# Two-layer trunk of SSD, RWKV, block attention, cross-attention and feed-forward

A Trainium2 kernel in Tile, and a series of changes to it. Each change is traced through the code, then its result is given.

The kernel runs 256 tokens of width 1024 through a recurrent mixing block (an SSD scan and an RWKV delta-rule solve), attention, cross-attention and feed-forward blocks with layer norms. `wload` loads weights on the SP queue and splits them into float32r high and low parts, TensorE accumulates the products in PSUM, and ScalarE and VectorE move the results to SBUF. The RWKV part goes through four groups of four heads: `rwkv_pairs` prepares two head pairs over two chunks of 128 tokens, and `rwkv_solve` inverts the triangular blocks, carries the state `st` from the first chunk to the second, adds the output into `yv` and applies the group norm. Rotating slots in SBUF and PSUM pools are shared by tag, and the waits come from the tracked reads and writes of each tile. `abreast` adds issue-order edges so that matmuls on different halves of the array follow each other.

## The inputs

The reference program's inputs, by name, type and shape:

~~~text
x: float32 [1, 256, 1024]
mem: float32 [1, 256, 1024]
even_w_in: float32 [1, 1024, 5904]
ssd_conv_w: float32 [1, 4, 1536]
ssd_conv_b: float32 [1, 1536]
ssd_dt_bias: float32 [1, 16]
ssd_a_log: float32 [1, 16]
ssd_d: float32 [1, 16]
ssd_norm_g: float32 [1, 1024]
rwkv_mu: float32 [1, 3328]
rwkv_w0: float32 [1, 1024]
rwkv_w2: float32 [1, 64, 1024]
rwkv_a0: float32 [1, 1024]
rwkv_a2: float32 [1, 64, 1024]
rwkv_g2: float32 [1, 128, 1024]
rwkv_k_k: float32 [1, 1024]
rwkv_k_a: float32 [1, 1024]
rwkv_r_k: float32 [1, 16, 64]
rwkv_lnx_g: float32 [1, 1024]
rwkv_lnx_b: float32 [1, 1024]
even_w_out: float32 [1, 2048, 1024]
odd_w_qkv: float32 [1, 1024, 3072]
odd_w_out: float32 [1, 1024, 1024]
ln_mix_g: float32 [2, 1024]
ln_mix_b: float32 [2, 1024]
xa_wq: float32 [2, 1024, 1024]
xa_wkv: float32 [2, 1024, 2048]
xa_wo: float32 [2, 1024, 1024]
ln_xa_g: float32 [2, 1024]
ln_xa_b: float32 [2, 1024]
ffn_w13: float32 [2, 1024, 5632]
ffn_w2: float32 [2, 2816, 1024]
ln_ffn_g: float32 [2, 1024]
ln_ffn_b: float32 [2, 1024]
~~~

## The kernel

This version passes the check below. Parts that the changes do not touch are left out, as marked.

~~~python
from contextlib import ExitStack
import concourse.bass as bass
import concourse.tile as tile
from concourse import mybir
import concourse._compat as _compat
def _warn_once_fixed(msg, *args, **kwargs):
    kwargs.pop("level", None)
_compat.warn_once_per_call_stack = _warn_once_fixed
_compat.log.warn_once_per_call_stack = _warn_once_fixed
try:
    bass.log.warn_once_per_call_stack = _warn_once_fixed
except Exception:
    pass
F32 = mybir.dt.float32
FR = mybir.dt.float32r
BF = mybir.dt.bfloat16
U8 = mybir.dt.uint8
AF = mybir.ActivationFunctionType
OP = mybir.AluOpType
AX = mybir.AxisListType
PSUM = bass.MemoryType.PSUM
P = 128
S = 256
D = 1024
KT = D // P
HID = 2816
ALPHA = 4.0 ** 0.25
LN_EPS = 1e-5
RMS_EPS = 1e-5
LNX_EPS = 64e-5
EXPM05 = 0.6065306597126334
NEG = -1.0e30
C_Z, C_XBC, C_DT, C_RW = 0, 1024, 2560, 2576
WB = 5
def row_bcast(ap, n):
    return bass.AP(tensor=ap.tensor, offset=ap.offset, ap=[[0, P], [1, n]])
class Trunk:
    def __init__(self, ctx, tc, d, out, tap=None):
# ... lines 39 to 41 left out
        self.const = ec(tc.tile_pool(name="const", bufs=1))
        self.wraw = ec(tc.tile_pool(name="wraw", bufs=4))
        self.whi = ec(tc.tile_pool(name="whi", bufs=4))
        self.high = []
        self.more, self.wn = None, 0
        self.small = ec(tc.tile_pool(name="small", bufs=4))
        self.pj = ec(tc.tile_pool(name="pj", bufs=3, space=PSUM))
        self.s1 = ec(tc.tile_pool(name="s1", bufs=3, space=PSUM))
        self.s2 = ec(tc.tile_pool(name="s2", bufs=2, space=PSUM))
        self.consts()
        self.idle = self.s2.tile([P, P], F32, name="s2")
        self.warm(6, self.ones, self.ones)
    def consts(self):
        nc, c = self.nc, self.const
        self.jp = c.tile([P, P], F32, name="jp")
        nc.gpsimd.iota(self.jp, pattern=[[1, P]], base=0, channel_multiplier=-1,
                       allow_small_or_imprecise_dtypes=True)
        self.ident = c.tile([P, P], F32, name="ident")
        self.idi = nc.vector.tensor_scalar(self.ident, self.jp, 0.0, None, op0=OP.is_equal)
        self.tri = c.tile([P, P], F32, name="tri")
        nc.vector.tensor_scalar(self.tri, self.jp, 0.0, None, op0=OP.is_ge)
        self.ones = c.tile([P, P], F32, name="ones")
        nc.vector.memset(self.ones, 1.0)
        self.rmask = c.tile([P, 2, 2, P], U8, name="rmask")
# ... lines 66 to 68 left out
        self.pcol = c.tile([P, 1], F32, name="pcol")
        nc.gpsimd.iota(self.pcol, pattern=[[0, 1]], base=0, channel_multiplier=1,
                       allow_small_or_imprecise_dtypes=True)
        self.ctri = c.tile([P, P + 1], F32, name="ctri")
        half = c.tile([P, 4], F32, name="half")
        nc.vector.tensor_scalar(half[:, 0:1], self.pcol, 64.0, EXPM05, op0=OP.is_lt, op1=OP.mult)
        nc.vector.tensor_copy(self.ctri[:, 0:1], half[:, 0:1])
        nc.vector.tensor_scalar(self.ctri[:, 1:], self.tri, -EXPM05, half[:, 0:1], op0=OP.mult, op1=OP.add)
        self.sel2 = c.tile([P, 2], F32, name="sel2")
        nc.vector.tensor_scalar(self.sel2[:, 0:1], self.pcol, 64.0, None, op0=OP.is_lt)
        nc.vector.tensor_scalar(self.sel2[:, 1:2], self.pcol, 64.0, None, op0=OP.is_ge)
        self.hones = c.tile([P, P], F32, name="hones")
# ... lines 81 to 83 left out
        self.rem = c.tile([P, 5], F32, name="rem")
        for h in range(4):
            nc.vector.tensor_reduce(self.rem[:, h:h + 1], self.ident[:, h::4], axis=AX.X, op=OP.add)
        nc.vector.scalar_tensor_tensor(self.rem[:, 4:5], self.rem[:, 2:3], 2.0, self.rem[:, 1:2], op0=OP.mult, op1=OP.add)
        nc.vector.scalar_tensor_tensor(self.rem[:, 4:5], self.rem[:, 3:4], 3.0, self.rem[:, 4:5], op0=OP.mult, op1=OP.add)
        self.identb = c.tile([P, P], BF, name="identb")
        nc.vector.tensor_copy(self.identb, self.ident)
        self.negm = c.tile([P, 4, P], BF, name="negm")
        nc.vector.tensor_scalar(self.negm[:, 0], self.jp, 0.0, NEG, op0=OP.is_lt, op1=OP.mult)
        for j in range(1, 4):
            nc.vector.tensor_copy(self.negm[:, j], self.negm[:, 0])
        self.selb = c.tile([P, 16], BF, name="selb")
        nc.vector.tensor_add(self.selb, self.ident[:, :16], self.ident[:, 64:80])
        nc.vector.tensor_add(self.selb, self.selb, self.ident[:, 96:112])
        self.leps = c.tile([P, 1], F32, name="leps")
        nc.vector.memset(self.leps, LNX_EPS)
        self.mhalf = c.tile([P, 16], F32, name="mhalf")
        nc.vector.memset(self.mhalf, -0.5)
    def wload(self, w, k0, nk, c0, n, eng=None):
        nc = self.nc
        m = nk * n
        raw = self.wraw.tile([P, 1024], F32, name="wr")
        pool = self.whi
        if self.more is not None:
            self.wn = (self.wn + 1) % WB
            pool = self.whi if self.wn < 4 else self.more
        hi = pool.tile([P, 1024], FR, name="wh")
        lo = pool.tile([P, 1024], FR, name="wl")
        self.wdma = nc.sync.dma_start(
            raw[:, :m].rearrange("p (k n) -> p k n", k=nk),
            w[k0 * P:(k0 + nk) * P, c0:c0 + n].rearrange("(k p) n -> p k n", p=P))
        nc.scalar.copy(hi[:, :m], raw[:, :m])
        (eng or nc.vector).tensor_sub(lo[:, :m], raw[:, :m], hi[:, :m])
        return (hi[:, :m].rearrange("p (k n) -> p k n", k=nk),
                lo[:, :m].rearrange("p (k n) -> p k n", k=nk))
    def warm(self, n, a, b):
        for _ in range(n):
            self.nc.tensor.matmul(self.idle, a, b, start=True, stop=True)
    def abreast(self, products):
        last = None
        for f, a in products:
            if last is None:
                last = f(*a)
            else:
                with self.tc.issue_after(last.ins):
                    last = f(*a)
    def after_x(self):
        st = ExitStack()
        for i in self.last:
            st.enter_context(self.tc.issue_after(i.ins))
        return st
    def split(self, hi, lo, ps):
        return self.nc.scalar.copy(hi, ps), self.nc.vector.tensor_sub(lo, ps, hi)
    def proj_cols(self, w, c0, act):
        nc = self.nc
        ps = self.pj.tile([P, 2, S], F32, name="pj")
# ... lines 140 to 149 left out
    def proj_tok(self, w, r0, c0, act):
        nc = self.nc
        ps = self.pj.tile([P, 2, S], F32, name="pj")
# ... lines 153 to 162 left out
    def proj_rows(self, w, r0, cols, act, nt, hold=(0, 0), fill=(0, 0)):
# ... lines 164 to 166 left out
        for c, c0 in enumerate(cols):
            ps = [self.pj.tile([P, 512], F32, name="pj") for _ in range(2)]
            ws = {}
            def go(k2, t):
                hi, lo = ws[k2]
                ts = slice(t * P, (t + 1) * P)
                for j in range(2):
                    k = 2 * k2 + j
                    nc.tensor.matmul(ps[t], xh[:, k, ts], hi[:, j], start=k == 0, stop=False)
                    nc.tensor.matmul(ps[t], xh[:, k, ts], lo[:, j], start=False, stop=False)
                    nc.tensor.matmul(ps[t], xl[:, k, ts], hi[:, j], start=False, stop=k == nt - 1)
# ... lines 178 to 190 left out
    def fill(self, n):
        for _ in range(n):
            next(self.filler)
    def steps(self, w, r0, cols, act, done):
        xh, xl = act[:2]
        for c, c0 in enumerate(cols):
            ps = [self.pj.tile([P, 512], F32, name="pj") for _ in range(2)]
# ... lines 198 to 211 left out
    def transpose_tok(self, src, t, c, act, pool=None, name="s2"):
        nc = self.nc
        xh, xl = act[:2]
        tp = (pool or self.s2).tile([P, 4, P], F32, name=name)
        for j in range(4):
            nc.tensor.transpose(tp[:, j], src[:, j * P:(j + 1) * P], self.ident)
        b = slice(c * 4, (c + 1) * 4)
        ts = slice(t * P, (t + 1) * P)
        return self.split(xh[:, b, ts], xl[:, b, ts], tp)
    def act_tile(self, pool, name, nblk=KT, moving=False):
        n = nblk * 2 * S
        o = (40, 0)[pool in self.high] if moving else (0, 88)[pool in self.high]
        a = pool.tile([P, n + 128], FR, name=name)[:, o:o + n].rearrange("p (k h n) -> p k h n", k=nblk, h=2)
        return a[:, :, 0], a[:, :, 1], a
    def proj_wide(self, w, c0, act, pool, name, tmp):
# ... lines 227 to 229 left out
        for j in range(2):
            ps = pool.tile([P, 2, S], F32, name=name)
# ... lines 232 to 234 left out
                def high():
                    nc.tensor.matmul(ps, hi[:, k % 4, s], both[:, k], start=k == 0, stop=k == KT - 1)
                def low():
                    nc.tensor.matmul(ps[:, 0], lo[:, k % 4, s], xh[:, k], start=False, stop=False)
# ... lines 239 to 242 left out
            nc.vector.tensor_add(t, t, ps[:, 0])
    def rsqrt(self, out, v, mul, add):
        self.nc.vector.tensor_scalar(out, v, mul, add, op0=OP.mult, op1=OP.add)
        self.nc.gpsimd.tensor_tensor(out, out, self.mhalf[:, :out.shape[1]], op=OP.pow)
    def layer_norm(self, x, prod, g, b, act, pool, scale=ALPHA, out=None):
        nc = self.nc
        gb = pool.tile([P, D], F32, name="lng")
        bb = pool.tile([P, D], F32, name="lnb")
        nc.sync.dma_start(gb, row_bcast(g, D))
        nc.sync.dma_start(bb, row_bcast(b, D))
        st = self.small.tile([P, 2, 2, 6], F32, name="lnst")
        for t, c, ps in prod:
# ... lines 255 to 262 left out
            mv = self.small.tile([P, 2], F32, name="lnmv")
            rs = self.small.tile([P, 1], F32, name="lnrs")
# ... lines 265 to 275 left out
    def softmax_rows(self, pr, scores, n, scale, mask=None):
        nc = self.nc
        mx = self.small.tile([P, 1], F32, name="smx")
        nm = self.small.tile([P, 1], F32, name="snm")
        sm = self.small.tile([P, 1], F32, name="ssm")
        rc = self.small.tile([P, 1], F32, name="src")
# ... lines 282 to 292 left out
    def fillers(self, fs, ms, y, xmix):
# ... lines 294 to 299 left out
        for i in range(4):
            cs = slice(i * 256, (i + 1) * 256)
            m = ms.tile([P, 2, S], F32, name="ms")
# ... lines 303 to 310 left out
        for t in range(2):
            for c in range(2):
                m = ms.tile([P, 2, S], F32, name="ms").rearrange("p t n -> p (t n)")
# ... lines 314 to 317 left out
        for l in range(2):
            w = d["xa_wkv"][l]
            for i in range(4):
                m = [ms.tile([P, 2, S], F32, name="ms").bitcast(FR) for _ in range(2)]
# ... lines 322 to 325 left out
            for i in range(4):
                m = [ms.tile([P, 2, S], F32, name="ms").bitcast(FR) for _ in range(2)]
# ... lines 328 to 331 left out
    def xattn(self, layer, act, kt, v, outT):
        nc, d = self.nc, self.d
        with self.tc.tile_pool(name="xb", bufs=3) as xb:
            oh, ol = outT[:2]
            wq = d["xa_wq"][layer]
            q2 = [xb.tile([P, 4, S], FR, name="xq2" + n, bufs=1) for n in "hl"]
            for t, c, ps in self.proj_rows(wq, 0, (0,), act, KT, hold=(4,), fill=(1 - layer, 0)):
                m = xb.tile([P, 512], F32, name="xqm", bufs=2)
# ... lines 340 to 342 left out
            def triple(out, a, b, start, stop):
                for n, (i, j) in enumerate(((0, 0), (0, 1), (1, 0))):
                    nc.tensor.matmul(out, a(i), b(j), start=start and n == 0, stop=stop and n == 2)
            def query(h):
                qs.append([xb.tile([P, 2, S], FR, name="xq" + n, bufs=2) for n in "hl"])
                self.split(*qs[h], self.proj_cols(wq, h * 256, act))
            def scores(h):
                sc = self.s1.tile([P, 2, S], F32, name="s1")
                prs[h] = xb.tile([P, 2, S], F32, name="xpr")
                for t in range(2):
                    for k in range(2):
                        triple(sc[:, t], lambda i: qs[h][i][:, k, t * P:(t + 1) * P],
                               lambda j: kt[:, j, 2 * h + k], k == 0, k == 1)
                    self.softmax_rows(prs[h][:, t], sc[:, t], S, 1.0 / 16.0)
            def transposes(h):
                tp = self.s2.tile([P, 2, 2, P], F32, name="s2")
                for t in range(2):
                    for m in range(2):
                        nc.tensor.transpose(tp[:, m, t], prs[h][:, t, m * P:(m + 1) * P], self.ident)
                pts[h] = [xb.tile([P, 2, S], FR, name="xpT" + n, bufs=2) for n in "hl"]
                self.split(*(p.rearrange("p m n -> p (m n)") for p in pts[h]), tp.rearrange("p m t n -> p (m t n)"))
            def values(h):
                ov = self.s1.tile([P, 2, S], F32, name="s1")
                for j in range(2):
                    for m in range(2):
                        triple(ov[:, j], lambda i: v[:, i, m, (2 * h + j) * P:(2 * h + j + 1) * P],
                               lambda j: pts[h][j][:, m], m == 0, m == 1)
                self.split(oh[:, 2 * h:2 * h + 2], ol[:, 2 * h:2 * h + 2], ov)
# ... lines 371 to 373 left out
    def ffn(self, layer, act, hT):
        nc, d = self.nc, self.d
        w13, w2 = d["ffn_w13"][layer], d["ffn_w2"][layer]
        with self.tc.tile_pool(name="fb", bufs=3) as fb:
            gate = [fb.tile([P, 512], F32, name="ffr") for _ in range(2)]
# ... lines 379 to 384 left out
            for i in range(2, HID // 256):
                sg = fb.tile([P, 2, S], F32, name="ffg")
                su = fb.tile([P, 2, S], F32, name="ffu", bufs=2)
# ... lines 388 to 395 left out
    def moba(self, act, outT):
# ... lines 397 to 399 left out
        with self.tc.tile_pool(name="ma", bufs=1) as ma, self.tc.tile_pool(name="mb", bufs=3) as mb:
            cmask = ma.tile([P, 2 * P], F32, name="cmask")
# ... lines 402 to 404 left out
            v = ma.tile([P, 2, D], F32, name="mv")
            qT, kT, prs, pts = {}, {}, {}, {}
            def half(i, **k):
                for t, _, ps in self.proj_rows(w, 0, (2 * D + 512 * i,), act, KT, **k):
                    nc.scalar.copy(v[:, t, i * 512:(i + 1) * 512], ps)
            def query(i):
                qT[i] = mb.tile([P, 2, S], F32, name="mq")
                nc.scalar.copy(qT[i], self.proj_cols(w, i * 256, act))
            def key(i):
                kT[i] = mb.tile([P, 2, S], F32, name="mk")
                nc.scalar.copy(kT[i], self.proj_cols(w, D + i * 256, act))
            def scores(i):
                for j in range(2):
                    scs = [self.s1.tile([P, 512], F32, name="s1") for _ in range(2)]
                    def score(o, n, r):
                        rs = slice(64 * r, 64 * r + 64)
                        return nc.tensor.matmul(scs[r][:, o:o + n], qT[i][rs, j, o:o + P], kT[i][rs, j, :n],
                                                start=True, stop=True)
                    self.abreast([(score, (o, n, r)) for o, n in ((0, P), (P, S)) for r in (1, 0)])
                    for r, sc in enumerate(scs):
                        pr = prs[i, j, r] = mb.tile([P, 3 * P], F32, name="mpr", bufs=6)
                        self.softmax_rows(pr[:, :P], sc[:, :P], P, 0.125, cmask[:, P:])
                        self.softmax_rows(pr[:, P:], sc[:, P:3 * P], S, 0.125, cmask)
            def transposes(i):
                for j in range(2):
                    for r in range(2):
                        tp = self.s1.tile([P, 512], F32, name="s1")
                        for m in range(3):
                            nc.tensor.transpose(tp[:, m * P:(m + 1) * P], prs[i, j, r][:, m * P:(m + 1) * P], self.ident)
                        pts[i, j, r] = mb.tile([P, 3 * P], F32, name="mpT", bufs=6)
                        nc.scalar.copy(pts[i, j, r], tp[:, :3 * P])
            def values(i):
                ov = self.s2.tile([P, 2, S], F32, name="s2")
                for j in range(2):
                    def value(r, m, o, k, first, last):
                        h = 4 * i + 2 * j + r
                        return nc.tensor.matmul(ov[64 * r:64 * r + 64, j, o:o + P], v[:, m, 64 * h:64 * h + 64],
                                                pts[i, j, r][:, k:k + P], start=first, stop=last)
                    self.abreast([(value, (r,) + u) for u in ((0, 0, 0, True, True), (0, P, P, True, False), (1, P, S, False, True))
                                  for r in (1, 0)])
                self.split(oh[:, 2 * i:2 * i + 2], ol[:, 2 * i:2 * i + 2], ov)
# ... lines 446 to 450 left out
    def vector_rows(self, pool):
# ... lines 452 to 457 left out
        vr = pool.tile([P, P], F32, name="vr")
# ... lines 459 to 465 left out
    def vectors(self, vr):
        nc = self.nc
        self.vec = self.const.tile([P, P], F32, name="vec")
        tp = self.s2.tile([P, 512], F32, name="s2")
        nc.tensor.transpose(tp[:, :P], vr, self.ident)
        nc.scalar.copy(self.vec, tp[:, :P])
        self.omu = self.const.tile([P, 26], F32, name="omu")
        nc.vector.tensor_scalar(self.omu, self.vec[:, :26], -1.0, 1.0, op0=OP.mult, op1=OP.add)
        self.oka = self.const.tile([P, 8], F32, name="oka")
        k = self.vat["ka"]
        nc.vector.tensor_scalar(self.oka, self.vec[:, k:k + 8], -1.0, 1.0, op0=OP.mult, op1=OP.add)
    def v(self, n, b):
        k = self.vat[n] + b
        return self.vec[:, k:k + 1]
    def ssd_dt(self, act, pool, sd):
        nc, d = self.nc, self.d
        w = d["even_w_in"][0]
        self.da = da = pool.tile([P, 2, 2, 16], F32, name="da")
        self.acum = acum = pool.tile([P, 3, 16], F32, name="acum")
        self.dec = dec = pool.tile([P, 2, 16], F32, name="dec")
        self.nacum = pool.tile([P, 2, 16], F32, name="nacum")
        self.arow = arow = pool.tile([112, 2, P], BF, name="arow")
        da3 = sd.tile([P, 2, 112], F32, name="da3")
        nc.vector.memset(da3.rearrange("p c h -> p (c h)"), 0.0)
        dv = sd.tile([P, 2, 16], F32, name="dv")
# ... lines 491 to 493 left out
        pdt = self.pj.tile([P, S], F32, name="pj")
# ... lines 495 to 501 left out
        raw = sd.tile([16, S], F32, name="dtr")
# ... lines 503 to 507 left out
        tp = self.s2.tile([P, 2, 16], F32, name="s2")
        for c in range(2):
            nc.tensor.transpose(tp[:, c], raw[:, c * P:(c + 1) * P], self.ident[:16, :16])
        q = sd.tile([P, 4, 2, 16], F32, name="dtq")
# ... lines 512 to 533 left out
        ar = self.s2.tile([P, 2, P], F32, name="s2")
        for c in range(2):
            nc.tensor.matmul(ar[:112, c], da3[:, c], self.tri, start=True, stop=True)
        rest = sd.tile([112, 2, P], F32, name="rest")
# ... lines 538 to 542 left out
        ac = self.s2.tile([P, 48], F32, name="s2")
# ... lines 544 to 553 left out
    def ssd_scan(self, act, y, sa, sb, dt, fill):
# ... lines 555 to 557 left out
        drow = sa.tile([P, 16], F32, name="drow")
        nc.gpsimd.dma_start(drow, row_bcast(d["ssd_d"][0], 16))
        bc = sa.tile([P, 4, S], F32, name="bc")
        xdt = sa.tile([P, 2, D], F32, name="xdt")
        prev = sa.tile([P, 2, 512], F32, name="prev")
        cbm = sa.tile([P, 4, P], F32, name="cbm")
        bt = sa.tile([P, 2, P], F32, name="bt")
        def heads(a, n):
            return a.rearrange("p (h n) -> p h n", h=n)
        def bcast(a, n):
            return a.unsqueeze(2).to_broadcast([P, n, 64])
        units, pend = [(g, c, hh) for g in range(2) for c in range(2) for hh in range(2)], None
        for i in (4, 5, 0, 1, 2, 3):
# ... lines 571 to 573 left out
            cv = sb.tile([P, 2, S], F32, name="cv")
# ... lines 575 to 581 left out
            if i >= 4:
                nc.scalar.activation(bc[:, 2 * (i - 4):2 * (i - 4) + 2], cv, AF.Silu)
                if i == 5:
                    cb = self.s2.tile([P, 4, P], F32, name="s2")
# ... lines 586 to 591 left out
                    tp = self.s2.tile([P, 2, P], F32, name="s2")
# ... lines 593 to 597 left out
            tp = self.s2.tile([P, 2, 2, P], F32, name="s2")
# ... lines 599 to 607 left out
            if i % 2:
                g = i // 2
                xd = sb.tile([P, 512], F32, name="xd")
                nc.vector.tensor_mul(heads(xd, 8), heads(xdt[:, 0, g * 512:(g + 1) * 512], 8),
                                     bcast(dec[:, 0, 8 * g:8 * g + 8], 8))
                st = self.s2.tile([P, 512], F32, name="s2")
# ... lines 614 to 623 left out
    def ssd_decay(self, u, cbm, sb):
# ... lines 625 to 627 left out
        row = self.s2.tile([P, 4, P], F32, name="s2")
        m = sb.tile([P, 4, P], F32, name="m")
# ... lines 630 to 638 left out
    def ssd_heads(self, u, m, y, xdt, bc, prev, sb):
# ... lines 640 to 643 left out
        yp = self.s2.tile([P, 2, 256], F32, name="s2")
# ... lines 645 to 651 left out
        if c == 1:
            y2 = sb.tile([P, 256], F32, name="y2")
# ... lines 654 to 657 left out
    def ssd_gate(self, act, y, so, sob):
        nc, d = self.nc, self.d
        ng = so.tile([P, D], F32, name="ng")
        with self.tc.issue_after(self.wdma.ins):
            nc.gpsimd.dma_start(ng, row_bcast(d["ssd_norm_g"][0], D))
        ss = so.tile([P, 4], F32, name="ss")
        def done(t, c, ps):
            cs = slice(c * 512, (c + 1) * 512)
            ys = y[:, t, cs]
            k = 2 * t + c
            z = sob.tile([P, 512], F32, name="z")
            nc.scalar.activation(z, ps, AF.Silu)
            nc.vector.tensor_mul(ys, ys, z)
            nc.scalar.activation(z, ys, AF.Square, accum_out=ss[:, k:k + 1])
            self.rsqrt(ss[:, k:k + 1], ss[:, k:k + 1], 1.0 / 512.0, RMS_EPS)
            nc.vector.scalar_tensor_tensor(ys, ys, ss[:, k:k + 1], ng[:, cs], op0=OP.mult, op1=OP.mult)
        return self.steps(d["even_w_in"][0], 0, (C_Z, C_Z + 512), act, done)
    def shift(self, out, p, b):
        nc = self.nc
        nc.scalar.activation(out, p, AF.Copy, scale=self.omu[:, b:b + 1])
        nc.vector.scalar_tensor_tensor(out[:, 1:], p[:, :S - 1], self.vec[:, b:b + 1], out[:, 1:],
                                       op0=OP.mult, op1=OP.add)
    def rwkv_lora(self, act, pool, dt):
        nc, d = self.nc, self.d
        self.th = th = pool.tile([65, S], F32, name="th")
        self.lo = lo = pool.tile([P, S], F32, name="lo")
        self.sgl = sgl = pool.tile([P, S], F32, name="sgl")
# ... lines 685 to 692 left out
    def rwkv_rates(self, h, qa, qb):
        nc, d = self.nc, self.d
        ld = qa.tile([P, 2, 512], F32, name="ld")
        aa = qa.tile([P, 4, S], F32, name="aa")
        qs = slice(h * 512, (h + 1) * 512)
        wv = qb.tile([P, 2, 2, P], F32, name="art").rearrange("p a t n -> p (a t n)")[:65]
# ... lines 699 to 702 left out
        av = qb.tile([P, 2, 2, P], F32, name="art").rearrange("p a t n -> p (a t n)")
        nc.sync.dma_start(av[64:], d["rwkv_a2"][0, :, qs])
        after.__exit__(None, None, None)
        for t in range(2):
            p = self.s1.tile([P, 512], F32, name="s1")
            nc.tensor.matmul(p, self.th[:, t * P:(t + 1) * P], wv, start=True, stop=True)
            nc.scalar.activation(ld[:, t], p, AF.Sigmoid)
        for b in range(0, 4, 2):
            p = self.s1.tile([P, 2, S], F32, name="s1")
# ... lines 712 to 715 left out
        self.tc.keep_in_program_order(nc.scalar.preload_act_table_set("natural_log_exp_and_others"))
        return ld, aa
    def rwkv_pairs(self, q, act, ro, ld, aa, ks, qb, chain):
        nc, d = self.nc, self.d
        w = d["even_w_in"][0]
        o = dict(rx=ro.tile([P, 4, 192], F32, name="rx"), yv=ro.tile([P, 2, 256], F32, name="yv"),
                 vt=ro.tile([P, 2, 256], F32, name="vt"), esc=ro.tile([P, 2], F32, name="esc"),
                 bon=ro.tile([P, 2, 4], F32, name="bon"), ar=ro.tile([P, 2, P], F32, name="ar"),
                 kb=ro.tile([P, 2, 2, P], F32, name="kb"), ab=self.ab[q % 2])
        tl = {}
        for n, k in (("k", 1), ("r", 0), ("v", 2)):
            tl[n] = qb.tile([P, 2, S], F32, name="s" + n, bufs=1 if n == "v" else 2)
# ... lines 728 to 730 left out
        tp = self.s1.tile([P, 2, 2, P], F32, name="s1")
        for t in range(2):
            for j in range(2):
                nc.tensor.transpose(tp[:, t, j], tl["v"][:, j, t * P:(t + 1) * P], self.ident)
        nc.scalar.copy(o["vt"], tp.rearrange("p t j n -> p t (j n)"))
        back = [self.rwkv_pair(2 * q + c, c, tl["r"][:, c], tl["k"][:, c],
                               ld[:, :, (2 * (q % 2) + c) * P:(2 * (q % 2) + c + 1) * P],
                               aa[:, 2 * (q % 2) + c], ks[c], o, qb) for c in range(2)]
        if q < 3:
            next(self.filler)
# ... lines 741 to 743 left out
        for f in back:
            f()
        return o
    def rwkv_pair(self, b, c, r, k, ld, aa, ks, o, qb):
        nc = self.nc
        cs = slice(c * P, (c + 1) * P)
        rx, yv, vt, ab, kb = o["rx"][:, 2 * c:2 * c + 2], o["yv"][:, :, cs], o["vt"][:, :, cs], o["ab"][:, c], o["kb"][:, c]
        def chunks(a):
            return a.rearrange("p (t n) -> p t n", t=2)
        kk = qb.tile([P, S], F32, name="kk")
        rn = qb.tile([P, S], F32, name="rn")
        nc.scalar.activation(rn, k, AF.Square, scale=self.v("kk", b))
        p = self.s1.tile([P, S], F32, name="s1")
        nc.tensor.matmul(p, self.hones, rn, start=True, stop=True)
        nc.vector.tensor_scalar(rn, p, 1e-24, None, op0=OP.max)
        nc.scalar.activation(rn, rn, AF.Ln)
        nc.scalar.activation(rn, rn, AF.Exp, scale=-0.5)
        nc.vector.scalar_tensor_tensor(kk, k, self.v("kk", b), rn, op0=OP.mult, op1=OP.mult)
        k2 = qb.tile([P, S], F32, name="k2")
        nb = qb.tile([P, S], F32, name="nb")
        nc.scalar.activation(k2, aa, AF.Identity, scale=self.v("ka", b), bias=self.oka[:, b:b + 1])
        nc.gpsimd.tensor_mul(k2, k2, k)
        nc.vector.scalar_tensor_tensor(nb, kk, -1.0, aa, op0=OP.mult, op1=OP.mult)
        nc.vector.scalar_tensor_tensor(rn, r, self.v("rk", b), k2, op0=OP.mult, op1=OP.mult)
        p = self.s1.tile([P, 2, 2], F32, name="s1")
        for t in range(2):
            nc.tensor.matmul(p[:, t], rn[:, t * P:(t + 1) * P], self.sel2, start=True, stop=True)
        nc.vector.tensor_copy(o["bon"][:, :, 2 * c:2 * c + 2], p)
        p = self.s1.tile([P, 2, 256], F32, name="s1")
        for t in range(2):
            nc.tensor.matmul(p[:, t, :P + 1], ld[:, t], self.ctri, start=True, stop=True)
        ep = qb.tile([P, 2, P + 1], F32, name="ep")
        em = qb.tile([P, 2, P + 1], F32, name="em")
        nc.scalar.activation(ep, p[:, :, :P + 1], AF.Exp)
        nc.scalar.activation(em, p[:, :, :P + 1], AF.Exp, scale=-1.0)
        nc.vector.tensor_mul(o["esc"][:, c:c + 1], ep[:, 0, P:P + 1], em[:, 1, 0:1])
        art = qb.tile([P, 2, 2, P], F32, name="art")
        kt, bt = chunks(k2), chunks(nb)
        nc.vector.tensor_mul(art[:, :, 0], chunks(kk), ep[:, :, :P])
        nc.vector.tensor_mul(art[:, :, 1], chunks(r), ep[:, :, 1:])
        nc.gpsimd.tensor_mul(kt, kt, em[:, :, 1:])
        nc.vector.tensor_mul(bt, bt, em[:, :, 1:])
        nc.scalar.copy(o["ar"][:, c], art[:, 1, 1])
        def back():
            tp = self.s1.tile([P, 3, P], F32, name="s1")
            nc.tensor.transpose(tp[:, 0], kt[:, 0], self.ident)
            nc.tensor.transpose(tp[:, 1], bt[:, 0], self.ident)
            nc.tensor.transpose(tp[:, 2], art[:, 1, 0], self.ident)
            nc.scalar.copy(kb, tp[:, :2])
            nc.scalar.copy(rx[:, :, 128:], tp[:, 2].rearrange("p (h n) -> p h n", h=2))
            for src, dst in ((bt, ab), (kt, ks)):
                ps = [self.s1.tile([P, 2, 2, P], F32, name="s1") for _ in range(2)]
                def score(t, h):
                    hs = slice(64 * h, 64 * h + 64)
                    return nc.tensor.matmul(ps[h][:, t], src[hs, t], art[hs, t], start=True, stop=True)
                self.abreast([(score, (t, h)) for t in range(2) for h in (1, 0)])
                for h in range(2):
                    nc.vector.copy_predicated(dst[:, :, h], self.rmask, ps[h])
            for t in range(2):
                p = self.s1.tile([P, 2, 2, 64], F32, name="s1")
                for a in range(2):
                    for h in range(2):
                        nc.tensor.matmul(p[:, a, h], ks[:, t, h, a], vt[:, t, 64 * h:64 * h + 64], start=True, stop=True)
                nc.scalar.copy(rx[:, :, 64 * t:64 * t + 64], p[:, 0])
                nc.scalar.copy(yv[:, t], p[:, 1].rearrange("p h n -> p (h n)"))
        return back
    def rwkv_solve(self, q, fin, o, dp):
        nc, d = self.nc, self.d
        rx, yv, vt = o["rx"], o["yv"], o["vt"]
        ab = o["ab"].rearrange("p c t r a n -> p (c t r) a n")
        dd, st = self.dd, self.st
        c1 = dp.tile([P, 32, 8], F32, name="c1")
        c2 = dp.tile([P, 32, 32], F32, name="c2")
        c3 = dp.tile([P, 32, 8], F32, name="c3")
        c4 = dp.tile([P, 8, 8, 4], F32, name="c4")
        tmp = dp.tile([P, 128], F32, name="otmp")
        for i in range(4):
            bs = slice(32 * i, 32 * i + 32)
            nc.scalar.copy(c1[bs].rearrange("p t u -> p u t"), ab[bs, :, 0, bs])
            nc.gpsimd.memset(ab[bs, :, 0, bs], 0.0)
        nc.vector.transpose(c2.rearrange("p t (u h) -> p t u h", u=8), c1.unsqueeze(3).to_broadcast([P, 32, 8, 4]))
        nc.vector.tensor_copy(c3, self.unit)
        for j in range(31):
            n, m = 31 - j, (j + 4) // 4
            if m <= 2:
                for i in range(m):
                    nc.vector.scalar_tensor_tensor(c3[:, j + 1:, i], c2[:, j + 1:, j], c3[:, j, i:i + 1], c3[:, j + 1:, i],
                                                   op0=OP.mult, op1=OP.add)
                continue
            tv = tmp[:, :n * m].rearrange("p (n m) -> p n m", n=n)
# ... lines 834 to 838 left out
        for i in range(4):
            bs = slice(32 * i, 32 * i + 32)
            nc.scalar.copy(dd[bs, :, bs].rearrange("p u (m h) -> p u m h", h=4),
                                  c4[bs].rearrange("p m u h -> p u m h"))
        for c in range(2):
            mp = self.s2.tile([P, 4, P], F32, name="s2")
            us = slice(4 * c, 4 * c + 4)
            for u in range(4):
                nc.tensor.matmul(mp[:, u], dd[:, 4 * c + u], ab[:, 4 * c + u, 0], start=True, stop=True)
            nc.scalar.copy(ab[:, us, 0], mp)
        de = dp.tile([P, 8, P], F32, name="de")
        for c in range(2):
            mp = self.s2.tile([P, 4, P], F32, name="s2")
            for u in range(4):
                nc.tensor.transpose(mp[:, u], dd[:, 4 * c + u], self.ident)
            nc.scalar.copy(de[:, 4 * c:4 * c + 4], mp)
        qs = slice(q * 256, (q + 1) * 256)
        g2 = dp.tile([P, 256], F32, name="g2")
        lg = dp.tile([P, 256], F32, name="lxg")
        lb = dp.tile([P, 256], F32, name="lxb")
# ... lines 859 to 861 left out
        uu = dp.tile([P, 2, 4, 64], F32, name="uu")
        qm = dp.tile([P, 4, 64], F32, name="qm")
        qt = dp.tile([P, 2, P], F32, name="qt")
        xs, nx = rx, dp.tile([P, 4, 192], F32, name="xs")
        for n in range(4):
            lo = (0, 64, 96, 0)[n]
            for t in range(2):
                cs = slice(64 * t, 64 + 128 * t)
                p = self.s2.tile([P, 4, 64 + 64 * t], F32, name="s2")
                for h in range(4):
                    u = 4 * (h // 2) + 2 * t + h % 2
                    nc.tensor.matmul(p[lo:, h], de[:, u] if n == 3 else ab[:, u, 0, lo:], xs[:, h, cs], start=True, stop=True)
                if n < 3:
                    nc.vector.tensor_add(nx[lo:, :, cs], rx[lo:, :, cs], p[lo:])
                else:
                    nc.scalar.copy(uu[:, t], p[:, :, :64])
                    if t == 1:
                        nc.scalar.copy(qm, p[:, :, 64:])
            xs = nx
        p = self.s2.tile([P, 2, P], F32, name="s2")
        u0 = uu[:, 0].rearrange("p h n -> p (h n)")
        for c in range(2):
            cs = slice(c * P, (c + 1) * P)
            nc.tensor.matmul(p[:, c], o["kb"][:, c, 0], vt[:, 0, cs], start=True, stop=False)
            nc.tensor.matmul(p[:, c], o["kb"][:, c, 1], u0[:, cs], start=False, stop=True)
        for r in range(2):
            hs = slice(64 * r, 64 * r + 64)
            nc.vector.tensor_mul(st[hs, :, r], p[hs, :, hs], o["esc"][hs].unsqueeze(2).to_broadcast([64, 2, 64]))
        tp = self.s2.tile([P, 2, P], F32, name="s2")
        qf = qm.rearrange("p h n -> p (h n)")
        for c in range(2):
            nc.tensor.transpose(tp[:, c], qf[:, c * P:(c + 1) * P], self.ident)
        nc.scalar.copy(qt, tp)
        p = self.s2.tile([P, 4, 64], F32, name="s2")
        for h in range(4):
            nc.tensor.matmul(p[:, h], qt[:, h // 2], st[:, h // 2, h % 2], start=True, stop=True)
        nc.vector.tensor_add(uu[:, 1], uu[:, 1], p)
        p = self.s2.tile([P, 2, 4, 64], F32, name="s2")
        for t in range(2):
            for h in range(4):
                u = 4 * (h // 2) + 2 * t + h % 2
                if t == 1:
                    nc.tensor.matmul(p[:, t, h], o["ar"][:, h // 2], st[:, h // 2, h % 2], start=True, stop=False)
                nc.tensor.matmul(p[:, t, h], ab[:, u, 1], uu[:, t, h], start=t == 0, stop=True)
        y = yv.rearrange("p t n -> p (t n)")
        nc.vector.tensor_add(y, y, p.rearrange("p t h n -> p (t h n)"))
        y3 = y.rearrange("p (h n) -> p h n", h=8)
        mv = self.small.tile([P, 3, 8], F32, name="lxm")
        sq = dp.tile([P, 8, P], F32, name="de")[:, :4].rearrange("p u n -> p (u n)")
        sq3 = sq.rearrange("p (h n) -> p h n", h=8)
        def bc(a):
            return a.unsqueeze(2).to_broadcast([P, 8, 64])
        def two(a):
            return a.unsqueeze(1).to_broadcast([P, 2, 256])
        nc.vector.tensor_reduce(mv[:, 0], y3, axis=AX.X, op=OP.add)
        nc.vector.tensor_scalar(mv[:, 0], mv[:, 0], -1.0 / 64.0, None, op0=OP.mult)
        nc.vector.tensor_add(y3, y3, bc(mv[:, 0]))
        nc.scalar.square(sq, y)
        nc.vector.tensor_reduce(mv[:, 1], sq3, axis=AX.X, op=OP.add)
        rs, nv = mv[:, 2], mv[:, 1]
        nc.scalar.activation(rs, nv, AF.Ln, scale=1.0 / 64.0, bias=self.leps)
        nc.vector.tensor_scalar(nv, nv, -0.5 / 64.0, -0.5 * LNX_EPS, op0=OP.mult, op1=OP.add)
        nc.scalar.activation(rs, rs, AF.Exp, scale=-0.5)
        nc.vector.tensor_mul(nv, nv, rs)
        nc.vector.tensor_mul(nv, nv, rs)
        nc.vector.scalar_tensor_tensor(rs, nv, 1.5, rs, op0=OP.add, op1=OP.mult)
        pg = self.s2.tile([P, 2, 256], F32, name="s2")
        for t in range(2):
            nc.tensor.matmul(pg[:, t], self.sgl[:, t * P:(t + 1) * P], g2, start=True, stop=True)
        nc.vector.tensor_mul(y3, y3, bc(rs))
        nc.vector.tensor_mul(yv, yv, two(lg))
        for t in range(2):
            for h in range(4):
                nc.scalar.activation(sq3[:, 4 * t + h], vt[:, t, 64 * h:64 * h + 64], AF.Copy,
                                     scale=o["bon"][:, t, h:h + 1])
        sq2 = sq.rearrange("p (t n) -> p t n", t=2)
        nc.vector.tensor_add(sq2, sq2, two(lb))
        nc.vector.tensor_add(yv, yv, sq2)
        nc.vector.tensor_mul(yv, yv, pg)
        if q < 3:
            nc.sync.dma_start(fin[:, :, qs], yv)
def trunk(tc, d, out, tap=None):
    with ExitStack() as ctx:
        T = Trunk(ctx, tc, d, out, tap)
        nc = tc.nc
        slot = ctx.enter_context(tc.tile_pool(name="slot", bufs=1))
        def load_act(src, pool, side="right"):
            a = T.act_tile(pool, "act", moving=True)
            with tc.tile_pool(name="ldx", bufs=4, side=side) as lx:
                for t in range(2):
                    for c in range(2):
                        m = lx.tile([P, 512], F32, name="ldx")
                        nc.sync.dma_start(m, src[t * P:(t + 1) * P, c * 512:(c + 1) * 512])
                        T.last = T.transpose_tok(m, t, c, a, T.pj, "pj")
                        T.warm((0, 3, 1, 2)[2 * t + c], T.ident, m[:, :P])
            return a
# ... lines 958 to 962 left out
        fs = ctx.enter_context(tc.tile_pool(name="fs", bufs=1))
        ms = ctx.enter_context(tc.tile_pool(name="ms", bufs=4))
        with ExitStack() as mix:
            rp = mix.enter_context(tc.tile_pool(name="rp", bufs=1))
            sdp = ExitStack()
            dt = T.ssd_dt(act, rp, sdp.enter_context(tc.tile_pool(name="sd", bufs=1)))
# ... lines 969 to 972 left out
            y = yp.enter_context(tc.tile_pool(name="yp", bufs=1, side="right")).tile([P, 2, D], F32, name="y")
            with tc.tile_pool(name="sa", bufs=1) as sa, \
                    tc.tile_pool(name="sb", bufs=2, side="right") as sb:
# ... lines 976 to 978 left out
            ro = mix.enter_context(tc.tile_pool(name="ro", bufs=2))
            with tc.tile_pool(name="qa", bufs=1) as qa, tc.tile_pool(name="qb", bufs=2) as qb, ExitStack() as dps:
                ks = [qa.tile([P, 2, 2, 2, P], F32, name="ks%d" % i) for i in range(2)]
                for k in ks:
                    nc.gpsimd.memset(k.rearrange("p t r a n -> p (t r a n)"), 0.0)
                T.unit = qa.tile([P, 32, 8], F32, name="unit")
# ... lines 985 to 987 left out
                T.ab = [qa.tile([P, 2, 2, 2, 2, P], F32, name="ab%d" % i) for i in range(2)]
# ... lines 989 to 991 left out
                for q in range(4):
# ... lines 993 to 995 left out
                    if q == 0:
                        yp.close()
                        dp = dps.enter_context(tc.tile_pool(name="dp", bufs=1, side="right"))
                        T.dd = dp.tile([P, 8, P], F32, name="dd")
                        nc.gpsimd.memset(T.dd.rearrange("p u n -> p (u n)"), 0.0)
                        T.st = dp.tile([P, 2, 2, 64], F32, name="st")
# ... lines 1002 to 1007 left out
            resp = ctx.enter_context(tc.tile_pool(name="resp", bufs=1, side="right"))
            keep = ctx.enter_context(tc.tile_pool(name="keep", bufs=1, side="right"))
            T.high.append(keep)
            x = resp.tile([P, 2, D], F32, name="x")
            nc.sync.dma_start(x, xmix)
            yT = T.act_tile(keep, "act")
            f3 = mix.enter_context(tc.tile_pool(name="f3", bufs=1)).tile([P, 2, 768], F32, name="f3")
            nc.sync.dma_start(f3, fin[:, :, :768])
            for q in range(4):
                src = o["yv"] if q == 3 else f3[:, :, q * 256:(q + 1) * 256]
                tp = T.s2.tile([P, 2, 2, P], F32, name="s2")
# ... lines 1019 to 1024 left out
        T.more = ctx.enter_context(tc.tile_pool(name="more", bufs=WB - 4))
        lnp = ctx.enter_context(tc.tile_pool(name="lnp", bufs=1))
        pools = [slot, keep]
        def act_next(moving=False):
            pools.reverse()
            return T.act_tile(pools[1], "act", moving=moving)
        def ln(prod, n, layer, **k):
            a = None if k.get("out") is not None else act_next(True)
            T.layer_norm(x, prod, d["ln_%s_g" % n][layer], d["ln_%s_b" % n][layer], a, lnp, **k)
            return a
        for layer in range(2):
            kvs = ExitStack()
            kvp = kvs.enter_context(tc.tile_pool(name="kvp", bufs=1, side="right"))
# ... lines 1038 to 1043 left out
            kt = kvp.tile([P, 2, KT, S], FR, name="memk")
            v = kvp.tile([P, 2, 2, D], FR, name="memv")
# ... lines 1046 to 1051 left out
            with tc.tile_pool(name="hT", bufs=1) as hp:
# ... lines 1053 to 1056 left out
_INS = ["x", "mem", "even_w_in", "ssd_conv_w", "ssd_conv_b", "ssd_dt_bias", "ssd_a_log", "ssd_d", "ssd_norm_g",
# ... lines 1058 to 1060 left out
def kernel(**inputs):
# ... lines 1062 to 1066 left out
    for name in _INS:
        a = np.ascontiguousarray(inputs[name])
        arrays[f"in_{name}_dram"] = a
        d[name] = nc.dram_tensor(f"in_{name}_dram", a.shape, mybir.dt.from_np(a.dtype), kind="ExternalInput").ap()
    out = nc.dram_tensor("out_0_dram", (1, S, D), F32, kind="ExternalOutput").ap()
# ... lines 1072 to 1076 left out
~~~

## The check

Each version is built for the chip and then run in the instruction-level simulator with its race detector on. The run must end, and the outputs must be finite and agree with the reference within bounds. A version can fail by a data race (a PSUM bank conflict among them), a semaphore race, a deadlock, NaN or inf, wrong values, a read of memory that it has not written, or a refusal by the build. The simulator fills memory that was never written with NaN and refuses most reads of bytes that still belong to an earlier tile. Tile gives a tile its slot at its first write; tiles of one tag take their slots in the order in which the code first writes them, while other ready work may be reordered; a deadlock over slots is found when the kernel is built.

## Change 1, to the kernel above

This one passes the check and is taken as given; a later change starts from it.

~~~diff
--- before.py
+++ after.py
@@ -97,6 +97,9 @@
         nc.vector.tensor_add(self.selb, self.selb, self.ident[:, 96:112])
         self.leps = c.tile([P, 1], F32, name="leps")
         nc.vector.memset(self.leps, LNX_EPS)
+        self.teps = c.tile([P, 2], F32, name="teps")
+        nc.vector.memset(self.teps[:, 0:1], 1e-24)
+        nc.vector.memset(self.teps[:, 1:2], -1e-24)
         self.mhalf = c.tile([P, 16], F32, name="mhalf")
         nc.vector.memset(self.mhalf, -0.5)
     def wload(self, w, k0, nk, c0, n, eng=None):
~~~

## Change 2, on top of change 1

~~~diff
--- before.py
+++ after.py
@@ -750,7 +750,8 @@
     def rwkv_pair(self, b, c, r, k, ld, aa, ks, o, qb):
         nc = self.nc
         cs = slice(c * P, (c + 1) * P)
-        rx, yv, vt, ab, kb = o["rx"][:, 2 * c:2 * c + 2], o["yv"][:, :, cs], o["vt"][:, :, cs], o["ab"][:, c], o["kb"][:, c]
+        rx, vt, ab, kb = o["rx"][:, 2 * c:2 * c + 2], o["vt"][:, :, cs], o["ab"][:, c], o["kb"][:, c]
+        yT = o["yv"].rearrange("p c (t n) -> p c t n", t=2)[:, c]
         def chunks(a):
             return a.rearrange("p (t n) -> p t n", t=2)
         kk = qb.tile([P, S], F32, name="kk")
@@ -758,8 +759,8 @@
         nc.scalar.activation(rn, k, AF.Square, scale=self.v("kk", b))
         p = self.s1.tile([P, S], F32, name="s1")
         nc.tensor.matmul(p, self.hones, rn, start=True, stop=True)
-        nc.vector.tensor_scalar(rn, p, 1e-24, None, op0=OP.max)
-        nc.scalar.activation(rn, rn, AF.Ln)
+        nc.scalar.activation(rn, p, AF.Relu, bias=self.teps[:, 1:2])
+        nc.scalar.activation(rn, rn, AF.Ln, bias=self.teps[:, 0:1])
         nc.scalar.activation(rn, rn, AF.Exp, scale=-0.5)
         nc.vector.scalar_tensor_tensor(kk, k, self.v("kk", b), rn, op0=OP.mult, op1=OP.mult)
         k2 = qb.tile([P, S], F32, name="k2")
@@ -771,7 +772,7 @@
         p = self.s1.tile([P, 2, 2], F32, name="s1")
         for t in range(2):
             nc.tensor.matmul(p[:, t], rn[:, t * P:(t + 1) * P], self.sel2, start=True, stop=True)
-        nc.vector.tensor_copy(o["bon"][:, :, 2 * c:2 * c + 2], p)
+        nc.scalar.copy(o["bon"][:, :, 2 * c:2 * c + 2], p)
         p = self.s1.tile([P, 2, 256], F32, name="s1")
         for t in range(2):
             nc.tensor.matmul(p[:, t, :P + 1], ld[:, t], self.ctri, start=True, stop=True)
@@ -779,7 +780,7 @@
         em = qb.tile([P, 2, P + 1], F32, name="em")
         nc.scalar.activation(ep, p[:, :, :P + 1], AF.Exp)
         nc.scalar.activation(em, p[:, :, :P + 1], AF.Exp, scale=-1.0)
-        nc.vector.tensor_mul(o["esc"][:, c:c + 1], ep[:, 0, P:P + 1], em[:, 1, 0:1])
+        nc.scalar.activation(o["esc"][:, c:c + 1], ep[:, 0, P:P + 1], AF.Copy, scale=em[:, 1, 0:1])
         art = qb.tile([P, 2, 2, P], F32, name="art")
         kt, bt = chunks(k2), chunks(nb)
         nc.vector.tensor_mul(art[:, :, 0], chunks(kk), ep[:, :, :P])
@@ -803,12 +804,16 @@
                 for h in range(2):
                     nc.vector.copy_predicated(dst[:, :, h], self.rmask, ps[h])
             for t in range(2):
-                p = self.s1.tile([P, 2, 2, 64], F32, name="s1")
-                for a in range(2):
-                    for h in range(2):
-                        nc.tensor.matmul(p[:, a, h], ks[:, t, h, a], vt[:, t, 64 * h:64 * h + 64], start=True, stop=True)
-                nc.scalar.copy(rx[:, :, 64 * t:64 * t + 64], p[:, 0])
-                nc.scalar.copy(yv[:, t], p[:, 1].rearrange("p h n -> p (h n)"))
+                p = self.s1.tile([P, 2, P], F32, name="s1")
+                p0 = p[:, 0].rearrange("p (h n) -> p h n", h=2)
+                for h in range(2):
+                    nc.tensor.matmul(p0[:, h], ks[:, t, h, 0], vt[:, t, 64 * h:64 * h + 64], start=True, stop=True)
+                def own(h):
+                    hs = slice(64 * h, 64 * h + 64)
+                    return nc.tensor.matmul(p[hs, 1], vt[:, t, hs], ks[:, t, h, 1], start=True, stop=True)
+                self.abreast([(own, (h,)) for h in range(2)])
+                nc.scalar.copy(rx[:, :, 64 * t:64 * t + 64], p0)
+                nc.scalar.copy(yT[:, t], p[:, 1])
         return back
     def rwkv_solve(self, q, fin, o, dp):
         nc, d = self.nc, self.d
@@ -828,7 +833,7 @@
         nc.vector.tensor_copy(c3, self.unit)
         for j in range(31):
             n, m = 31 - j, (j + 4) // 4
-            if m <= 2:
+            if m == 1:
                 for i in range(m):
                     nc.vector.scalar_tensor_tensor(c3[:, j + 1:, i], c2[:, j + 1:, j], c3[:, j, i:i + 1], c3[:, j + 1:, i],
                                                    op0=OP.mult, op1=OP.add)
@@ -899,15 +904,23 @@
         for h in range(4):
             nc.tensor.matmul(p[:, h], qt[:, h // 2], st[:, h // 2, h % 2], start=True, stop=True)
         nc.vector.tensor_add(uu[:, 1], uu[:, 1], p)
-        p = self.s2.tile([P, 2, 4, 64], F32, name="s2")
+        p = self.s2.tile([P, 2, 2, P], F32, name="s2")
+        def carried(c, r):
+            return nc.tensor.matmul(p[64 * r:64 * r + 64, c, 1], st[:, c, r], o["ar"][:, c], start=True, stop=False)
+        def inner(t, c, r):
+            return nc.tensor.matmul(p[64 * r:64 * r + 64, c, t], uu[:, t, 2 * c + r], ab[:, 4 * c + 2 * t + r, 1],
+                                    start=t == 0, stop=True)
+        for c in range(2):
+            self.abreast([(inner, (0, c, r)) for r in range(2)])
+        for c in range(2):
+            self.abreast([(carried, (c, r)) for r in range(2)] + [(inner, (1, c, r)) for r in range(2)])
+        y = yv.rearrange("p t n -> p (t n)")
+        nc.vector.tensor_add(y, y, p.rearrange("p c t n -> p (c t n)"))
+        tp = self.s2.tile([P, 2, 2, P], F32, name="s2")
         for t in range(2):
-            for h in range(4):
-                u = 4 * (h // 2) + 2 * t + h % 2
-                if t == 1:
-                    nc.tensor.matmul(p[:, t, h], o["ar"][:, h // 2], st[:, h // 2, h % 2], start=True, stop=False)
-                nc.tensor.matmul(p[:, t, h], ab[:, u, 1], uu[:, t, h], start=t == 0, stop=True)
-        y = yv.rearrange("p t n -> p (t n)")
-        nc.vector.tensor_add(y, y, p.rearrange("p t h n -> p (t h n)"))
+            for c in range(2):
+                nc.tensor.transpose(tp[:, t, c], y[:, (2 * c + t) * P:(2 * c + t + 1) * P], self.ident)
+        yt = tp.rearrange("p t c (h n) -> p (t c h) n", h=2)
         y3 = y.rearrange("p (h n) -> p h n", h=8)
         mv = self.small.tile([P, 3, 8], F32, name="lxm")
         sq = dp.tile([P, 8, P], F32, name="de")[:, :4].rearrange("p u n -> p (u n)")
@@ -916,9 +929,9 @@
             return a.unsqueeze(2).to_broadcast([P, 8, 64])
         def two(a):
             return a.unsqueeze(1).to_broadcast([P, 2, 256])
-        nc.vector.tensor_reduce(mv[:, 0], y3, axis=AX.X, op=OP.add)
+        nc.vector.tensor_reduce(mv[:, 0], yt, axis=AX.X, op=OP.add)
         nc.vector.tensor_scalar(mv[:, 0], mv[:, 0], -1.0 / 64.0, None, op0=OP.mult)
-        nc.vector.tensor_add(y3, y3, bc(mv[:, 0]))
+        nc.vector.tensor_add(y3, yt, bc(mv[:, 0]))
         nc.scalar.square(sq, y)
         nc.vector.tensor_reduce(mv[:, 1], sq3, axis=AX.X, op=OP.add)
         rs, nv = mv[:, 2], mv[:, 1]
~~~

The change has back() and rwkv_solve accumulate yv with channels on partitions and transpose it before the group norm, moves several rwkv_pair operations to ScalarE, and narrows the c3 branch to m == 1. Two things are to be checked: whether yT, p and yt agree on the order of c, t and h, and whether each carried partial sum keeps its written-bits until its inner matmul.

`yT` places pair c, chunk t, token n of `o["yv"]` at free index 256c + 128t + n. `own` has `vt[:, t, hs]` as stationary operand, so head h's channels take partitions 64h to 64h + 63. In `rwkv_solve`, `p` is `[P, 2, 2, P]` in c, t, n order with head r on partitions 64r onward, so `tensor_add` joins equal indices. Block 2c + t of `y` is transposed into `tp[:, t, c]`. Row 4t + 2c + h of `yt` therefore matches that row of `y3`, with tokens on partitions. The orders agree.

`p` fills one 2 KiB bank. By the Trainium skill's PSUM page, a start clears written-bits in that bank only on the 32-partition quadrants written: 0 and 1 for `carried(c, 0)`, 2 and 3 for `carried(c, 1)`. Accesses to one bank keep code order, so both `inner(1, c, r)` of c = 0 precede `carried(1, 0)`. No start on the same quadrants falls between a carried sum and its inner matmul. The t = 0 blocks lose bits, not data.

Verdict: it passes the check.

Result: the version passed the check.

## Change 3, on top of change 2

~~~diff
--- before.py
+++ after.py
@@ -833,7 +833,7 @@
         nc.vector.tensor_copy(c3, self.unit)
         for j in range(31):
             n, m = 31 - j, (j + 4) // 4
-            if m == 1:
+            if m <= 2:
                 for i in range(m):
                     nc.vector.scalar_tensor_tensor(c3[:, j + 1:, i], c2[:, j + 1:, j], c3[:, j, i:i + 1], c3[:, j + 1:, i],
                                                    op0=OP.mult, op1=OP.add)
~~~

The change widens the branch in rwkv_solve that updates c3 column by column with scalar_tensor_tensor from m == 1 to m <= 2. Two things are to be checked: whether the m columns updated at each j cover every entry of c3 that the step must change, and whether c3[:, j, i:i + 1] is final before the instruction that takes it as scalar operand.

`m = (j + 4) // 4` is j // 4 + 1, which is 2 for j = 4 to 7. `c1` is broadcast to 4 copies h and `c3` has 8 columns; the view `"p u (m h) -> p u m h"` at `dd` numbers these 32 columns as 4i + h. Row j of a triangular inverse has entries only at columns up to j, so i is at most j // 4. `for i in range(m)` updates columns 0 and 1 over all rows from j + 1, the same m columns that the other path's n by m `tv` spans. The cover is complete.

Step j takes its scalars from row j and writes rows j + 1 to 31. For j = 4 to 7, column 0 of row j was last written by step j - 1. So was column 1 from j = 5; at j = 4 it holds the value from `tensor_copy(c3, self.unit)`. The Trainium skill's VectorE page shows such a same-engine scalar read coming out stale when it directly follows the write with no semaphore between. The read overlaps a tracked write of `c3`, so the wait is generated and the scalar is final.

Verdict: it passes the check.

Result: the version passed the check.

## Change 4, to the kernel above

~~~diff
--- before.py
+++ after.py
@@ -893,18 +893,27 @@
             nc.tensor.transpose(tp[:, c], qf[:, c * P:(c + 1) * P], self.ident)
         nc.scalar.copy(qt, tp)
         p = self.s2.tile([P, 4, 64], F32, name="s2")
-        for h in range(4):
-            nc.tensor.matmul(p[:, h], qt[:, h // 2], st[:, h // 2, h % 2], start=True, stop=True)
+        for c in range(2):
+            nc.tensor.matmul(p[:, 2 * c:2 * c + 2].rearrange("p r n -> p (r n)"), qt[:, c],
+                             st[:, c].rearrange("p r n -> p (r n)"), start=True, stop=True)
         nc.vector.tensor_add(uu[:, 1], uu[:, 1], p)
-        p = self.s2.tile([P, 2, 4, 64], F32, name="s2")
+        p = self.s2.tile([P, 2, 2, P], F32, name="s2")
+        def carried(c, r):
+            return nc.tensor.matmul(p[64 * r:64 * r + 64, c, 1], st[:, c, r], o["ar"][:, c], start=True, stop=False)
+        def inner(t, c, r):
+            return nc.tensor.matmul(p[64 * r:64 * r + 64, c, t], uu[:, t, 2 * c + r], ab[:, 4 * c + 2 * t + r, 1],
+                                    start=t == 0, stop=True)
+        for c in range(2):
+            self.abreast([(inner, (0, c, r)) for r in range(2)])
+        for c in range(2):
+            self.abreast([(carried, (c, r)) for r in range(2)] + [(inner, (1, c, r)) for r in range(2)])
+        y = yv.rearrange("p t n -> p (t n)")
+        nc.vector.tensor_add(y, y, p.rearrange("p c t n -> p (c t n)"))
+        tp = self.s2.tile([P, 2, 2, P], F32, name="s2")
         for t in range(2):
-            for h in range(4):
-                u = 4 * (h // 2) + 2 * t + h % 2
-                if t == 1:
-                    nc.tensor.matmul(p[:, t, h], o["ar"][:, h // 2], st[:, h // 2, h % 2], start=True, stop=False)
-                nc.tensor.matmul(p[:, t, h], ab[:, u, 1], uu[:, t, h], start=t == 0, stop=True)
-        y = yv.rearrange("p t n -> p (t n)")
-        nc.vector.tensor_add(y, y, p.rearrange("p t h n -> p (t h n)"))
+            for c in range(2):
+                nc.tensor.transpose(tp[:, t, c], y[:, (2 * c + t) * P:(2 * c + t + 1) * P], self.ident)
+        yt = tp.rearrange("p t c (h n) -> p (t c h) n", h=2)
         y3 = y.rearrange("p (h n) -> p h n", h=8)
         mv = self.small.tile([P, 3, 8], F32, name="lxm")
         sq = dp.tile([P, 8, P], F32, name="de")[:, :4].rearrange("p u n -> p (u n)")
@@ -913,9 +922,9 @@
             return a.unsqueeze(2).to_broadcast([P, 8, 64])
         def two(a):
             return a.unsqueeze(1).to_broadcast([P, 2, 256])
-        nc.vector.tensor_reduce(mv[:, 0], y3, axis=AX.X, op=OP.add)
+        nc.vector.tensor_reduce(mv[:, 0], yt, axis=AX.X, op=OP.add)
         nc.vector.tensor_scalar(mv[:, 0], mv[:, 0], -1.0 / 64.0, None, op0=OP.mult)
-        nc.vector.tensor_add(y3, y3, bc(mv[:, 0]))
+        nc.vector.tensor_add(y3, yt, bc(mv[:, 0]))
         nc.scalar.square(sq, y)
         nc.vector.tensor_reduce(mv[:, 1], sq3, axis=AX.X, op=OP.add)
         rs, nv = mv[:, 2], mv[:, 1]
~~~

The change merges the qt-by-st matmuls per c, computes p with channels on partitions through carried and inner, and transposes y into yt for the mean and its subtraction. Two things are to be checked: whether yv as back() fills it has p's axis order where tensor_add joins them, and whether each carried partial sum keeps its written-bits until its inner matmul.

`back()` computes `p[:, a, h]` with `ks[:, t, h, a]` as stationary operand, so its output partitions are tokens. It copies `p[:, 1]` to `yv[:, t]`, which gives `o["yv"]` free index 256t + 128c + 64h + n. The new `p` has `uu[:, t, 2 * c + r]` as stationary operand: partitions are channels and the free index is 256c + 128t + token. `nc.vector.tensor_add(y, y, p.rearrange("p c t n -> p (c t n)"))` adds by position. At partition 5, index 130, it adds channel 5 of pair 0 at token 2 of chunk 1 to channel 2 of pair 1 at token 5 of chunk 0. The axis orders differ. The transposes then make p's addend token-major and turn the other addend out of place, so mean, norm and gate use mixed sums.

On written-bits, the Trainium skill's PSUM page limits a start's clearing to the quadrants written. `carried(c, 0)` and `carried(c, 1)` use disjoint quadrants, and both inner matmuls of one c precede the next c's start. That place holds; the values are wrong through the sum.

Verdict: it gives wrong values.

Result: the version gave wrong values.

~~~text
output 0 (1, 256, 1024): relative error 6.090e-01 (under 2e-2 is asked for); farthest at (0, 54, 433): 1.4406743049621582 for -1.7546743154525757
~~~

## Change 5, to the kernel above

~~~diff
--- before.py
+++ after.py
@@ -896,15 +896,23 @@
         for h in range(4):
             nc.tensor.matmul(p[:, h], qt[:, h // 2], st[:, h // 2, h % 2], start=True, stop=True)
         nc.vector.tensor_add(uu[:, 1], uu[:, 1], p)
-        p = self.s2.tile([P, 2, 4, 64], F32, name="s2")
+        p = self.s2.tile([P, 2, 2, P], F32, name="s2")
+        def carried(c, r):
+            return nc.tensor.matmul(p[64 * r:64 * r + 64, c, 1], st[:, c, r], o["ar"][:, c], start=True, stop=False)
+        def inner(t, c, r):
+            return nc.tensor.matmul(p[64 * r:64 * r + 64, c, t], uu[:, t, 2 * c + r], ab[:, 4 * c + 2 * t + r, 1],
+                                    start=t == 0, stop=True)
+        for c in range(2):
+            self.abreast([(inner, (0, c, r)) for r in range(2)])
+        for c in range(2):
+            self.abreast([(carried, (c, r)) for r in range(2)] + [(inner, (1, c, r)) for r in range(2)])
+        y = yv.rearrange("p t n -> p (t n)")
+        nc.vector.tensor_add(y, y, p.rearrange("p c t n -> p (c t n)"))
+        tp = self.s2.tile([P, 2, 2, P], F32, name="s2")
         for t in range(2):
-            for h in range(4):
-                u = 4 * (h // 2) + 2 * t + h % 2
-                if t == 1:
-                    nc.tensor.matmul(p[:, t, h], o["ar"][:, h // 2], st[:, h // 2, h % 2], start=True, stop=False)
-                nc.tensor.matmul(p[:, t, h], ab[:, u, 1], uu[:, t, h], start=t == 0, stop=True)
-        y = yv.rearrange("p t n -> p (t n)")
-        nc.vector.tensor_add(y, y, p.rearrange("p t h n -> p (t h n)"))
+            for c in range(2):
+                nc.tensor.transpose(tp[:, t, c], y[:, (2 * c + t) * P:(2 * c + t + 1) * P], self.ident)
+        yt = tp.rearrange("p t c (h n) -> p (t c h) n", h=2)
         y3 = y.rearrange("p (h n) -> p h n", h=8)
         mv = self.small.tile([P, 3, 8], F32, name="lxm")
         sq = dp.tile([P, 8, P], F32, name="de")[:, :4].rearrange("p u n -> p (u n)")
~~~

The change computes p in rwkv_solve through carried and inner with channels on partitions, adds it to y, and transposes y into tp, viewed as yt. Two things are to be checked: whether y3, as tensor_reduce reads it, has tokens on partitions and one head's channels along the free axis, and whether yv as back() fills it has p's axis order where tensor_add joins them.

`y3` is a view of `y`, and `tensor_reduce(mv[:, 0], y3, axis=AX.X, op=OP.add)` reads that view, as does `tensor_add(y3, y3, bc(mv[:, 0]))`. The transposes write `tp`, and `yt` is a view of `tp`, so neither alters `y`. The new `p` has `uu[:, t, 2 * c + r]` as stationary operand, which puts channels on partitions and free index 256c + 128t + token. In p's addend, row 0 of `y3` on partition 0 is thus channel 0 at tokens 0 to 63. The reduction sums tokens there instead of one head's channels.

`back()` copies `p[:, 1]`, computed with `ks[:, t, h, 1]` as stationary operand, into `yv[:, t]`: tokens on partitions, free index 256t + 128c + 64h + n. The `tensor_add` of `p` into `y` therefore joins, at partition 5 and index 130, channel 2 of pair 1 at token 5 with channel 5 of pair 0 at token 2 of chunk 1.

This mismatch is a separate fault and is met first, because the add feeds the reduction. The group norm then works on these sums, and finite wrong values reach the output.

Verdict: it gives wrong values.

Result: the version gave wrong values.

~~~text
output 0 (1, 256, 1024): relative error 3.050e-01 (under 2e-2 is asked for); farthest at (0, 128, 657): 0.17212149500846863 for -1.9487974643707275
~~~

## Change 6, on top of change 2

~~~diff
--- before.py
+++ after.py
@@ -901,8 +901,9 @@
             nc.tensor.transpose(tp[:, c], qf[:, c * P:(c + 1) * P], self.ident)
         nc.scalar.copy(qt, tp)
         p = self.s2.tile([P, 4, 64], F32, name="s2")
-        for h in range(4):
-            nc.tensor.matmul(p[:, h], qt[:, h // 2], st[:, h // 2, h % 2], start=True, stop=True)
+        for c in range(2):
+            nc.tensor.matmul(p[:, 2 * c:2 * c + 2].rearrange("p r n -> p (r n)"), qt[:, c],
+                             st[:, c].rearrange("p r n -> p (r n)"), start=True, stop=True)
         nc.vector.tensor_add(uu[:, 1], uu[:, 1], p)
         p = self.s2.tile([P, 2, 2, P], F32, name="s2")
         def carried(c, r):
~~~

The change replaces the four qt-by-st matmuls, one per head, by two that each take both heads of st[:, c] as a 128-column moving operand. Two things are to be checked: whether st[:, c, r] is zero on the partitions of the other head, and whether the flattened columns of p[:, 2 * c:2 * c + 2] land in the head order that uu[:, 1] uses.

`nc.vector.tensor_mul(st[hs, :, r], p[hs, :, hs], ...)` writes partitions 64r to 64r + 63 of `st[:, :, r]`. Both the removed matmul, on `st[:, h // 2, h % 2]`, and the new one contract all 128 partitions of `st[:, c, r]` with `qt[:, c]`. Column 64r + n of the moving operand feeds only output column 64r + n, so each result is the same sum of 128 products. Rows of the other head enter both forms with the same bytes, and putting two heads side by side joins no sums. The new matmul reads r = 0 and r = 1, so it depends on both writes of `st`.

`"p r n -> p (r n)"` maps column 64r + n to `p[:, 2 * c + r, n]`. With h = 2c + r, h // 2 is c and h % 2 is r, the head index by which `uu[:, t]` was copied from `p[:, :, :64]`. The slice is 128 contiguous columns of a 1 KiB tile in one bank. The second start clears the bank's written-bits but no data, and neither product accumulates. `tensor_add(uu[:, 1], uu[:, 1], p)` joins equal heads.

Verdict: it passes the check.

Result: the version passed the check.

## Change 7, on top of change 2

~~~diff
--- before.py
+++ after.py
@@ -780,7 +780,7 @@
         em = qb.tile([P, 2, P + 1], F32, name="em")
         nc.scalar.activation(ep, p[:, :, :P + 1], AF.Exp)
         nc.scalar.activation(em, p[:, :, :P + 1], AF.Exp, scale=-1.0)
-        nc.scalar.activation(o["esc"][:, c:c + 1], ep[:, 0, P:P + 1], AF.Copy, scale=em[:, 1, 0:1])
+        nc.vector.tensor_mul(o["esc"][:, c:c + 1], ep[:, 0, P:P + 1], em[:, 1, 0:1])
         art = qb.tile([P, 2, 2, P], F32, name="art")
         kt, bt = chunks(k2), chunks(nb)
         nc.vector.tensor_mul(art[:, :, 0], chunks(kk), ep[:, :, :P])
~~~

The change computes o["esc"][:, c:c + 1] as a VectorE tensor_mul of one column of ep and one of em, in place of a ScalarE Copy activation scaled by the em column. Two things are to be checked: whether ep and em are fully written by their Exp activations before VectorE reads them, and whether both columns of esc are written before rwkv_solve scales st by them.

Both `nc.scalar.activation` calls with `AF.Exp` write 2 by 129 elements per partition, all of `ep` and all of `em`. The new `tensor_mul` reads element 128 of `ep` and element 129 of `em`, both inside those writes. These are tracked reads across engines, so VectorE waits until ScalarE has completed both activations. `qb` has two buffers and each group makes two `ep` and two `em` tiles; a slot passes to the next group only after every accessor, this multiplication included. The inputs are complete.

`rwkv_pairs` calls `rwkv_pair` for c = 0 and c = 1 while it builds `back`, and only then returns `o`. The calls write columns 0 and 1 of `o["esc"]`, which is `[P, 2]`. `rwkv_solve` receives that `o`, and its read of `o["esc"][hs]` overlaps both writes, so scaling `st` waits for both. The product of the two columns equals `Copy` with `em` as scale. Both SBUF inputs start at partition 0, so the instruction is not one with mixed-quadrant inputs, from which the hang rule starts. Both columns are written before use.

Verdict: it passes the check.

Result: the version passed the check.
